# A change to a kernel

A Trainium2 kernel in Tile. Each change is traced through the code before it is run; then its result is given, and at the end why.

## The inputs

From the reference program:

~~~python
D_MODEL = 1024
BATCH = 1
SEQ = 256
DEPTH = 2
D_BRANCH = 512
M_HEADS = 4
M_HEAD_DIM = D_BRANCH // M_HEADS
M_CHUNK = 64
M_CONV = 4
R_BLOCKS = 8
R_BLOCK_DIM = D_BRANCH // R_BLOCKS
R_CONV = 4
R_C = 8.0
A_HEADS = 8
A_HEAD_DIM = D_BRANCH // A_HEADS
IDX_HEADS = 8
IDX_DIM = 64
TOPK_MAX = 256
Q_BLOCK = 128
ROPE_THETA = 10000.0
D_FF = 3 * D_MODEL
FFN_CONV = 3
EPS = 1e-6
IN_SPLITS = (
    2 * D_BRANCH,
    D_BRANCH,
    D_BRANCH,
    M_HEADS,
    M_HEADS,
    D_BRANCH,
    D_BRANCH,
    D_BRANCH,
    D_BRANCH,
    D_BRANCH,
    IDX_HEADS * IDX_DIM,
    IDX_DIM,
    IDX_HEADS,
    3 * D_MODEL,
)
N_IN = sum(IN_SPLITS)
DEPTH_2 = 1
D_MIX = 2 * D_MODEL
D_SSD = D_MIX // 2
D_SC = D_MIX - D_SSD
SSD_HEADDIM = 64
SSD_HEADS = D_SSD // SSD_HEADDIM
SSD_GROUPS = 4
SSD_HPG = SSD_HEADS // SSD_GROUPS
SSD_STATE = 128
SSD_CONV = 4
D_XBC = D_SSD + 2 * SSD_GROUPS * SSD_STATE
CHUNK = 128
SC_GROUPS = 16
SC_CONV = 3
N_META = 16
META_PAD = CHUNK - N_META
def setup_inputs(seed=0):
    out = dict(first_inputs(seed))
    for name, value in second_inputs(seed + 1).items():
        if name != "x":
            out[name + "_2"] = value
    return out
def setup_inputs(seed=0):
    import zlib
    import numpy as np
    out = dict(_drawn_inputs(seed))
    spreads = {}
    factors = {'mlstm_i_bias': 64.0,
     'rglru_b_a': 7.557,
     'rglru_b_x': 3.866,
     'ssd_norm_2': 10.044,
     'sc_norm_2': 11.072,
     'router_group_b_2': 24.818,
     'router_expert_b_2': 39.574,
     'norm_final_2': 8.067,
     'mlstm_conv_b': 2.917,
     'mlstm_norm': 2.784,
     'ssd_conv_b_2': 3.128,
     'norm_ffn_2': 7.451}
    for name, (base, spread) in spreads.items():
        noise = np.random.default_rng([zlib.crc32(name.encode()), seed]).standard_normal(out[name].shape)
        drawn = base * np.exp(spread * noise) if base else spread * noise
        out[name] = __import__('jax').numpy.asarray(drawn.astype(out[name].dtype))
    for name, factor in factors.items():
        out[name] = (out[name] * factor).astype(out[name].dtype)
    return out
~~~

## The kernel

This version passes the check below. Parts that the changes do not touch are left out, as marked.

~~~python
from contextlib import ExitStack
import concourse.bass as bass
import concourse.tile as tile
from concourse import mybir
from concourse._compat import with_exitstack
F32 = mybir.dt.float32
F32R = mybir.dt.float32r
I32 = mybir.dt.int32
BF16 = mybir.dt.bfloat16
AF = mybir.ActivationFunctionType
ALU = mybir.AluOpType
AX = mybir.AxisListType
# ... lines 13 to 19 left out
BIG = 1e30
# ... lines 21 to 27 left out
def tile_two_blocks(ctx: ExitStack, tc: tile.TileContext, I, out, dbg=None):
    nc = tc.nc
    V, S, G, PE = nc.vector, nc.scalar, nc.gpsimd, nc.tensor
# ... lines 31 to 74 left out
    with tc.tile_pool(name="ini", bufs=1) as ini:
# ... lines 76 to 97 left out
        V.tensor_scalar(ge, ji, 0.0, None, op0=ALU.is_ge)
        mask_t = c1p.tile([128, 256], F32, name="mask_t")
        V.tensor_scalar(mask_t, ge, 0.5, 2 * BIG, op0=ALU.subtract, op1=ALU.mult)
        vis = []
        for qt in range(2):
# ... lines 103 to 105 left out
            V.tensor_scalar(vq, le[:, :128 * (qt + 1)], 1.0, BIG, op0=ALU.subtract, op1=ALU.mult)
# ... lines 107 to 115 left out
    def split(hi, lo, src):
        S.activation(hi, src, AF.Copy)
        V.tensor_tensor(lo, src, hi.bitcast(F32), op=ALU.subtract)
    def split_rows(hl_, src, n):
        S.activation(hl_[0:n], src, AF.Copy)
        V.tensor_tensor(hl_[32:32 + n], src, hl_[0:n].bitcast(F32), op=ALU.subtract)
# ... lines 122 to 180 left out
        ps = bank()[:, :n1 - n0]
# ... lines 182 to 185 left out
        ps = [bank(), bank()]
# ... lines 187 to 235 left out
    def warm_root(f=AF.Ln):
        tc.keep_in_program_order(S.activation(warm, eps_c[:, 2:3], f))
# ... lines 238 to 242 left out
    def square_sum(ps, lo=NM, hi=TT2, g=None, fast=True):
        n = hi - lo
        sums = []
        def step(k):
            if k % 2 == 0:
                sums.append(sp.tile([128, 2, T], F32, name="sq", bufs=2)[:, :, :n])
            if g is not None:
                S.activation(sums[-1][:, k % 2], X[:, k, lo:hi], AF.Square, scale=g[:, k:k + 1])
# ... lines 251 to 260 left out
    def inv_root_cols(o, v, add=EPS / 4):
        q, z = (sp.tile([128, 2], F32, name=nm)[:, :v.shape[1]] for nm in ("cq", "cz"))
        S.activation(q, v, AF.Sqrt, bias=eps_c[:, 0:1])
        V.reciprocal(o, q)
        V.scalar_tensor_tensor(z, v, add, o, op0=ALU.add, op1=ALU.mult)
        V.tensor_tensor(z, z, q, op=ALU.add)
# ... lines 267 to 272 left out
    def inv_root(o, v, add=EPS / 4, bias=0):
        n = v.shape[1]
        q = sp.tile([128, T], F32, name="rq", bufs=1)[:v.shape[0], :n]
        S.activation(q, v, AF.Ln, bias=eps_c[:v.shape[0], bias:bias + 1])
        S.activation(q, q, AF.Exp, scale=-0.5)
        V.scalar_tensor_tensor(o, v, add, q, op0=ALU.add, op1=ALU.mult)
        V.tensor_tensor(o, o, q, op=ALU.mult)
        V.tensor_scalar(o, o, -0.25, 0.75, op0=ALU.mult, op1=ALU.add)
        V.tensor_tensor(o, o, q, op=ALU.mult)
# ... lines 282 to 292 left out
    class RawSplit:
        def __init__(self, g, before=0):
            self.g, self.lo = g, NM - before
            self.h, self.l = (raw8(F32R, T + before) for _ in range(2))
            if before:
                for dst, src in ((self.h, hh), (self.l, hl)):
                    S.activation(dst[:, :, :before], src[:, :, self.lo:NM].bitcast(F32), AF.Copy)
        def of(self, k, n0=NM, n1=TT2):
            return tuple(r[:, k, n0 - self.lo:n1 - self.lo] for r in (self.h, self.l))
        def __call__(self, p):
            with tc.high_priority(offset=URGENT):
                for k in (2 * p, 2 * p + 1):
                    h, l = self.of(k)
                    g = self.g[:, k:k + 1]
                    last = [S.activation(h, X[:, k, NM:], AF.Copy, scale=g),
                            V.scalar_tensor_tensor(l, X[:, k, NM:], g, h.bitcast(F32), op0=ALU.mult, op1=ALU.subtract)]
            return last
    def conv(o, ps, w, b, taps, n):
        if b is None:
            S.activation(o, ps, AF.Copy, scale=w(taps - 1))
        else:
            S.activation(o, ps, AF.Identity, bias=b, scale=w(taps - 1))
# ... lines 315 to 319 left out
        V.tensor_scalar(s, e, 2.0, None, op0=ALU.add)
        V.reciprocal(s, s)
        V.tensor_tensor(s, s, e, op=ALU.mult)
        V.tensor_tensor(s2, s, s, op=ALU.mult)
# ... lines 324 to 327 left out
        V.scalar_tensor_tensor(o, o, 2.0, s, op0=ALU.mult, op1=ALU.mult)
    def softplus(o, x, tmp):
        e, s, s2 = tmp
        V.tensor_scalar(e, x, -1.0, None, op0=ALU.mult)
        V.tensor_tensor(e, e, x, op=ALU.min)
        S.activation(e, e, AF.Exp)
        log1p_small(o, e, (s, s2))
        V.scalar_tensor_tensor(o, x, 0.0, o, op0=ALU.max, op1=ALU.add)
# ... lines 336 to 359 left out
    with ld_stack:
# ... lines 361 to 373 left out
        with tc.high_priority(offset=FIRST):
            def angles():
# ... lines 376 to 382 left out
                V.tensor_scalar(nrd, nrd, MAGIC, None, op0=ALU.subtract)
# ... lines 384 to 398 left out
            for q in range(2):
                for tt in range(2):
# ... lines 401 to 405 left out
                    copies.append(S.activation(xs, ps, AF.Copy) if tt else V.tensor_copy(xs, ps))
# ... lines 407 to 451 left out
    def block1(l):
# ... lines 453 to 455 left out
        def rope_into(dst, ps, c, s):
            n = ps.shape[1]
            sw = b1.tile([128, 2, T], F32, name="f2", bufs=6)[:, :n]
            for b in range(4):
                a = 32 * (b ^ 1)
                S.activation(sw[32 * b:32 * b + 32], ps[a:a + 32], AF.Copy)
# ... lines 462 to 487 left out
        ps = proj_few([(W, 5128, 64)], 64, NM, TT2, raw)
        rope_raw(kiT[:, None, :])(ps[:, None, :])
        ps = proj_few([(W, 5192, 8), (W, 2048, 8)], 16, NM, TT2, raw)
# ... lines 491 to 499 left out
        bias = []
        def index_chain():
            for qt in range(2):
                n = 128 * (qt + 1)
                acc = b1.tile([128, n], F32, name=f"acc{qt}")
                for hp in (0, 2):
                    for j in range(2):
# ... lines 507 to 512 left out
                        S.activation(rl, ps, AF.Relu, scale=0.125)
# ... lines 514 to 526 left out
                bq = b1.tile([128, n], F32, name=f"bias{qt}")
                V.tensor_scalar(bq, acc, -2e38, -BIG, op0=ALU.is_gt, op1=ALU.mult)
                V.tensor_tensor(bq, bq, vis[qt], op=ALU.add)
                bias.append(bq)
                dump(f"bias{l}{qt}", bq)
                yield
        def attention_chain():
            for qt, h0, nh in ((0, 0, 8), (1, 0, 4), (1, 4, 4)):
                while len(bias) <= qt:
# ... lines 536 to 539 left out
                for p in range(0, nh // 2, 2):
                    for j in range(2):
# ... lines 542 to 547 left out
                        V.scalar_tensor_tensor(sj[:, j, p:p + 2], ps, 0.125,
                                               bias[qt][:, None, :].to_broadcast([128, 2, n]),
# ... lines 550 to 554 left out
                for h in range(nh):
                    S.activation(s[:, h], s[:, h], AF.Exp, bias=nm[:, h:h + 1], accum_out=den[:, h:h + 1])
# ... lines 557 to 560 left out
                for h in range(hd, nh):
                    S.activation(s[:, h], s[:, h], AF.Copy, scale=den[:, h:h + 1])
                yield
                blocks = [(h, kt) for h in range(nh) for kt in range(qt + 1)]
                for q in range(2):
# ... lines 566 to 569 left out
                    S.activation(pt, ps, AF.Copy)
# ... lines 571 to 584 left out
        def gate_chain():
# ... lines 586 to 598 left out
            S.activation(lfi, ps, AF.Copy)
            V.tensor_tensor_scan(rows[:, 0], lfi[:, 0], zero[0:4].to_broadcast([4, T]), 0.0, op0=ALU.add, op1=ALU.add)
            V.tensor_tensor_scan(rows[:, 1], lfi[:, 0], lfi[:, 1], 0.0, op0=ALU.add, op1=ALU.max)
            V.tensor_tensor(rows[:, 2], lfi[:, 1], rows[:, 0], op=ALU.subtract)
            V.tensor_tensor(rows[:, 0], rows[:, 0], rows[:, 1], op=ALU.subtract)
# ... lines 604 to 612 left out
            S.activation(em, bm[:, :, 4:8], AF.Exp, scale=-1.0)
            yield
        def rglru_chain():
            for m in range(4):
# ... lines 617 to 621 left out
                S.activation(tr[:, 0], pg[:, 0], AF.Tanh, bias=rba[:, m:m + 1], scale=0.5)
                S.activation(tr[:, 1], pg[:, 1], AF.Tanh, bias=rbx[:, m:m + 1], scale=0.5)
                S.activation(ra[:, m], tr[:, 0], AF.Exp, bias=sc_n[:, m:m + 1], scale=sc_n[:, m:m + 1])
                S.activation(tr[:, 0], tr[:, 0], AF.Tanh, bias=sc_p[:, m:m + 1], scale=sc_p[:, m:m + 1])
# ... lines 626 to 638 left out
        def mlstm_chain():
# ... lines 640 to 642 left out
            for hp in range(2):
                Ps = []
                for j in range(2):
                    h = 2 * hp + j
                    ab = cbank()[:, :T]
                    PE.matmul(ab, lhsT=hot[:, h:h + 1].to_broadcast([64, 128]), rhs=rows2, start=True, stop=True)
                    e = b1.tile([128, 384], F32, name="f15", bufs=4)
                    V.scalar_tensor_tensor(e[:, 0:256], ab, bm[:, 0, h:h + 1], mask_t, op0=ALU.add, op1=ALU.min)
                    V.scalar_tensor_tensor(e[:, 256:384], ab[:, 128:256], bm[:, 1, h:h + 1], mask_t[:, :128],
                                           op0=ALU.add, op1=ALU.min)
                    S.activation(e, e, AF.Exp)
# ... lines 654 to 660 left out
                for tt in range(2):
# ... lines 662 to 669 left out
                    for j in range(2):
                        h = 2 * hp + j
                        S.activation(num[:, tt, h], pn[:, j, 0:128], AF.Copy, accum_out=mst[:, tt, 1, h:h + 1])
                    V.tensor_scalar(mst[:, tt, 1, hs], mst[:, tt, 1, hs], -1.0 / 128, None, op0=ALU.mult)
                    for j in range(2):
                        h = 2 * hp + j
                        sqm = b1.tile([128, 128], F32, name="sqm", bufs=2)
                        S.activation(sqm, num[:, tt, h], AF.Square, bias=mst[:, tt, 1, h:h + 1],
# ... lines 678 to 732 left out
        proj_tok(W, 4104, lambda tt, ps: S.activation(av[:, tt], ps, AF.Copy))
# ... lines 734 to 754 left out
        def mqk_done(c, ps):
            for j in range(2):
# ... lines 757 to 760 left out
                S.activation(th, y, AF.Tanh, scale=0.5)
# ... lines 762 to 766 left out
        proj_tok(W, 1024, lambda tt, ps: S.activation(
            vext[:, tt, :, 0:128], ps.rearrange("p (h v) -> p h v", h=4), AF.Copy))
        tick()
        og = f4([128, 4, T])
        def mo_done(c, ps):
            o = og[:, 2 * c:2 * c + 2]
            S.activation(o, ps, AF.Tanh, scale=0.5)
# ... lines 774 to 783 left out
        for n, i in enumerate((1, 2, 0)):
# ... lines 785 to 792 left out
            for mp in range(4):
                mg = mgs[mp // 2][:, 2 * (mp % 2):2 * (mp % 2) + 2]
                th = b1.tile([128, 2, T], F32, name="f2", bufs=6)
                proj(W, 5200 + 1024 * i + 256 * mp, lambda ps: S.activation(th, ps, AF.Tanh, scale=0.5))
# ... lines 797 to 810 left out
                if n == 2:
                    mh = b1.tile([128, 2, T], F32R, name="mh", bufs=2)
                    ml = b1.tile([128, 2, T], F32R, name="ml", bufs=2)
                    S.activation(mh, mg, AF.Copy, scale=0.5)
                    V.scalar_tensor_tensor(ml, mg, 0.5, mh.bitcast(F32), op0=ALU.mult, op1=ALU.subtract)
# ... lines 816 to 895 left out
        V.tensor_tensor(g_f1e, g_f1, g_f1, op=ALU.mult)
        V.tensor_scalar(g_f1e, g_f1e, EPS, None, op0=ALU.add)
# ... lines 898 to 902 left out
        V.tensor_scalar(g_f1e, g_f1e, 0.5, None, op0=ALU.mult)
        V.tensor_tensor(g12, P2["a"][0], P2["b"][0], op=ALU.mult)
        warm_root()
        ps = bank()[:, :NM]
# ... lines 907 to 911 left out
        scale_split(P2["a"][0], 0, NM)
        V.memset(rs[:, :NM], 1.0)
    prow2 = cp.tile([128, 2, 16], F32, name="prow2")
    Dcol = cp.tile([128, 8], F32, name="Dcol")
    g12 = cp.tile([128, 8], F32, name="g12")
    g_f1e = cp.tile([128, 8], F32, name="g_f1e")
    rbias = cp.tile([128, 20], F32, name="rbias")
    wr = cp.tile([128, KD, 20], F32, name="wr")
    before = cp.tile([128, 2, 128], BF16, name="before")
    down4 = cp.tile([128, 4], F32, name="down4")
    with c1:
        b1 = c1.enter_context(tc.tile_pool(name="b1", bufs=1, reuse_waits="tile"))
        fp = c1.enter_context(tc.tile_pool(name="fp", bufs=5, reuse_waits="tile"))
        def f5():
            return fp.tile([128, 4 * T], F32, name="f4")
        halves, fours = [], []
        def r4_():
            if not halves:
                w = raw8().rearrange("p k t -> p (k t)")
                halves.extend((w[:, :4 * T], w[:, 4 * TT2:4 * TT2 + 4 * T]))
            return halves.pop(0)
        def f4(shape):
            f = fours.pop(0)
            fours.append(f)
            return f().rearrange("p (a b c) -> p a b c", a=shape[1], b=shape[2]) if len(shape) == 4 else \
                f()[:, :shape[1] * shape[2]].rearrange("p (a b) -> p a b", a=shape[1])
        for l in range(2):
            block1(l)
            if "stop" in dbg and dbg["stop"] == l:
                return
    c2 = ExitStack()
    open_ring(ctx, "rb", 2, 0)
    bx = ctx.enter_context(tc.tile_pool(name="bx", bufs=1, reuse_waits="tile"))
    b2 = c2.enter_context(tc.tile_pool(name="b2", bufs=1, reuse_waits="tile"))
    W = I["w_in_2"][0]
    g_mix, scv, sbv, ssn, xcw, scn = P2["a"]
    g_f1, g_ffn = P2["b"]
    def roots():
        total()
        urgent(inv_root)(rs[:, NM:], st, EPS * EPS / 4, 1)
        tc.keep_in_program_order(S.activation(na, prow2[:, 1], AF.Exp))
    def residual():
        with tc.issue_after(z_ins[-1].ins):
            inv_root(s1, s1)
        for k in range(KD):
            V.scalar_tensor_tensor(X[:, k, NM:], X[:, k, NM:], g_f1[:, k:k + 1], s1, op0=ALU.mult, op1=ALU.mult)
        dump("xb1", X)
    warm_root()
    st = cbank()[:, :T]
    step, total = square_sum(st, g=g_f1e)
    na = b2.tile([128, 16], F32, name="na")
    s1 = b2.tile([128, T], F32, name="s1")
    Y = b2.tile([128, 16, T], F32, name="Y")
    dtp = b2.tile([128, 3, 16], F32, name="dtp")
    Ar = b2.tile([16, TT2], F32, name="Ar")
    Ak = b2.tile([128, 3, 16], F32, name="Ak")
    xdt = bx.tile([128, 3, D], F32, name="xdt")
    CB = b2.tile([128, 4, 416], F32, name="CB")
    tl = ((0, 128), (128, 256), (256, 272))
    def dt_chain(dts):
        ps = cbank()
        dt = b2.tile([128, 3, 16], F32, name="dt")
        V.memset(dt, 0.0)
        for i, (a, b) in enumerate(tl):
            PE.transpose(ps[:b - a, 16 * i:16 * i + 16], dts[:, a:b], ident[:16, :16])
        V.tensor_copy(dt[:, 0:2].rearrange("p a b -> p (a b)"), ps[:, 0:32])
        V.tensor_copy(dt[0:16, 2], ps[0:16, 32:48])
        V.tensor_tensor(dt, dt, prow2[:, 0:1].to_broadcast([128, 3, 16]), op=ALU.add)
        d3 = b2.tile([128, 3, 3, 16], F32, name="d3")
        softplus(dtp, dt, (d3[:, 0], d3[:, 1], d3[:, 2]))
        dA = b2.tile([128, 3, 16], F32, name="dA")
        V.scalar_tensor_tensor(dA, dtp, -1.0, na[:, None, :].to_broadcast([128, 3, 16]), op0=ALU.mult, op1=ALU.mult)
        yield
        yield
        ps = cbank()[0:16, :TT2]
        for i, (a, b) in enumerate(tl):
            PE.transpose(ps[:, a:b], dA[:b - a, i], ident[:b - a, :b - a])
        V.tensor_tensor_scan(Ar, ps, zero[0:16].to_broadcast([16, TT2]), 0.0, op0=ALU.add, op1=ALU.add)
        split_rows(rows2, Ar[:, NM:], 16)
        yield
        ps = cbank()
        for i, (a, b) in enumerate(tl):
            PE.transpose(ps[:b - a, 16 * i:16 * i + 16], Ar[:, a:b], ident[:16, :16])
        V.tensor_copy(Ak[:, 0:2].rearrange("p a b -> p (a b)"), ps[:, 0:32])
        V.tensor_copy(Ak[0:16, 2], ps[0:16, 32:48])
        yield
    def cb_chain():
        yield
        for g in range(4):
            ps = cbank()
# ... lines 1002 to 1009 stand in the diff
        for q in range(2):
            for i, (a, b) in enumerate(tl):
                ps = cbank()[:b - a]
                for m in range(4):
                    PE.transpose(ps[:, 128 * m:128 * m + 128], xs2[:, 4 * q + m, a:b], ident)
                V.tensor_tensor(xdt[:b - a, i, 512 * q:512 * q + 512].rearrange("p (h d) -> p h d", d=64),
                                ps.rearrange("p (h d) -> p h d", d=64),
                                dtp[:b - a, i, 8 * q:8 * q + 8][:, :, None].to_broadcast([b - a, 8, 64]), op=ALU.mult)
            yield
    def ssd_decay(m):
        es = []
        for h in (2 * m, 2 * m + 1):
# ... lines 1022 to 1035 stand in the diff
        return es
    def ssd_chain():
        es = ssd_decay(0)
        yield
        for m in range(8):
            nxt = ssd_decay(m + 1) if m < 7 else None
            po = cbank()[:, :T]
            for i, (a, b) in enumerate(tl):
                c0, q0 = (0, 256, 400)[i], (0, 112, 240)[i]
                for j in range(2):
                    h = 2 * m + j
                    PE.matmul(po[64 * j:64 * j + 64, q0:T], lhsT=xdt[:b - a, i, 64 * h:64 * h + 64],
                              rhs=es[j][:b - a, c0:c0 + T - q0], start=i == 0, stop=i == 2, skip_group_check=True)
            V.scalar_tensor_tensor(Y[:, m], xs2[:, m, NM:], Dcol[:, m:m + 1], po, op0=ALU.mult, op1=ALU.add)
            es = nxt
            yield
    def xbc_done(m, ps):
        y = b2.tile([128, TT2], F32, name="cy", bufs=3)
        conv(y, ps, lambda tap: scv[:, 16 * tap + m:16 * tap + m + 1], sbv[:, m:m + 1], 4, TT2)
        th = b2.tile([128, TT2], F32, name="cth", bufs=2)
        S.activation(th, y, AF.Tanh, scale=0.5)
        dst = xs2[:, m] if m < 8 else (B2[:, m - 8] if m < 12 else C2_[:, m - 12])
        V.scalar_tensor_tensor(dst, th, 1.0, y, op0=ALU.add, op1=ALU.mult)
    def xbc(c):
        proj(W, 1024 + 256 * c, lambda m, ps: xbc_done(2 * c + m, ps), 0, TT2, plain if c == 4 else None)
    held = []
    def sc_units(c):
        x = normed if c else raws["mix"].of
        gcs = [b2.tile([128, 258], F32, name="gc", bufs=3) for _ in range(2)]
        def c_done(m, ps):
            if c == 0:
                held.append(ps)
            elif c == 1:
                V.tensor_tensor(gcs[m], ps, rs[:, 14:], op=ALU.mult)
            else:
                S.activation(gcs[m], ps, AF.Copy)
        proj(W, 4112 + 256 * c, c_done, 14, TT2, (step, scaling(g12, 4, ahead=300), None, None)[c],
             raws["mix"].of if c < 2 else normed, cbank if c == 1 else bank)
        yield
        def h_done(m, ps):
            if c == 0 and len(held) < 4:
                held.append(ps)
                return
            gc = gcs[m]
            mm_ = 2 * c + m
            if c == 0:
                V.tensor_tensor(gc, held[m], rs[:, 14:], op=ALU.mult)
                V.tensor_tensor(gc, gc, rs[:, 14:], op=ALU.mult)
            V.tensor_tensor(gc, gc, ps, op=ALU.mult)
            y = Y[:, 8 + mm_]
            S.activation(y, gc[:, 2:258], AF.Copy, scale=xcw[:, 16 + mm_:17 + mm_])
            for j in (1, 2):
                V.scalar_tensor_tensor(y, gc[:, 2 - j:258 - j], xcw[:, 8 * (2 - j) + mm_:8 * (2 - j) + mm_ + 1], y,
                                       op0=ALU.mult, op1=ALU.add)
        proj(W, 5136 + 256 * c, h_done, 14, TT2, at_step(ROOT_AT, roots) if c == 0 else None, x)
        yield
        def b_done(ps):
            o = Y[:, 8 + 2 * c:10 + 2 * c]
            if c == 0:
                for m in range(2):
                    h_done(m, held[2 + m])
                V.tensor_tensor(o, o, rs[:, None, NM:].to_broadcast([128, 2, T]), op=ALU.mult)
            V.tensor_tensor(o, o, ps, op=ALU.mult)
        if c == 0:
            proj(W, 3088, b_done, per_k=scaling(g12, 0, ahead=300), x=x, bank=cbank)
        else:
            proj(W, 3088 + 256 * c, b_done)
        yield
    sc0, sc1 = sc_units(0), sc_units(1)
    for u in (sc0, sc0, sc0, sc1):
        next(u)
    BC, xs2 = raw8(), raw8()
    B2, C2_ = BC[:, 0:4], BC[:, 4:8]
    zw = b2.tile([128, 2, 64], F32, name="zw")
    tc.keep_in_program_order(V.memset(zw, 0.0))
    V.memset(zw[:, 0, 32:33], 1.0 / 256)
    V.memset(zw[0:64, 1, 32:33], 1.0 / 64)
    V.memset(zw[64:128, 1, 33:34], 1.0 / 64)
    m_a = b2.tile([128, 416], F32, name="m_a")
    ji2 = b2.tile([128, 416], I32, name="ji2")
# ... lines 1116 to 1123 stand in the diff
    step, total = square_sum(ps, fast=False)
    for k in range(KD):
        step(k)
    total()
    S.activation(s1, ps, AF.Copy)
    xbc(6)
    ps = proj_few([(W, 3072, 16)], 16, 0, TT2)
    dts = b2.tile([16, TT2], F32, name="dts")
    S.activation(dts, ps[0:16], AF.Copy)
    xbc(7)
    dtc = dt_chain(dts)
    chains.append(dtc)
    chains.append(cb_chain())
    for c in range(4):
        tick()
        xbc(c)
    xdc = xdt_chain()
    chains.append(xdc)
    for n, _ in enumerate(u for c in (1, 2, 3) for u in (sc1 if c == 1 else sc_units(c))):
        tick()
        if n == 1:
            finish(xdc)
            finish(dtc)
            ssc = ssd_chain()
            chains.append(ssc)
    hot64 = b2.tile([64, 1024], F32R, name="hot64")
    V.tensor_copy(hot64.rearrange("p (r c) -> p r c", c=64),
                  hot[:, 0:16].bitcast(F32)[:, :, None].to_broadcast([64, 16, 64]))
    epsg = b2.tile([32, 2], F32, name="epsg")
    V.memset(epsg[:, 0:1], EPS)
    V.memset(epsg[:, 1:2], 16 * EPS)
    def group_stat(ms, rg, ssd):
        st = bank()[0:32, :T]
        for i, m in enumerate(ms):
            sq = sp.tile([128, 2, T], F32, name="sq", bufs=2)[:, 0]
            S.activation(sq, Y[:, m], AF.Square)
            c = m // 2 if ssd else 2 * (m - 8)
            PE.matmul(st, lhsT=zw[:, 1 - ssd, 32 - c:64 - c], rhs=sq, start=i == 0, stop=i == len(ms) - 1)
        r = sp.tile([32, T], F32, name="rq", bufs=1)
        S.activation(r, st, AF.Sqrt, bias=epsg[:, ssd:ssd + 1])
        V.reciprocal(r, r)
        split_rows(rg, r, 32)
    def norm_out(p, n, rg):
        yh = b2.tile([128, 2, T], F32R, name="mh", bufs=2)
        yl = b2.tile([128, 2, T], F32R, name="ml", bufs=2)
        for j in range(2):
            m = 2 * p + j
            rb = bank()[:, :T]
            if m < 8:
                PE.matmul(rb, lhsT=hot[:, m // 2:m // 2 + 1].to_broadcast([64, 128]), rhs=rg, start=True, stop=True)
            else:
                PE.matmul(rb, lhsT=hot64[:, 128 * (m - 8):128 * (m - 8) + 128], rhs=rg, start=True, stop=True)
            g = ssn[:, m:m + 1] if m < 8 else scn[:, m - 8:m - 7]
            V.scalar_tensor_tensor(Y[:, m], Y[:, m], g, rb, op0=ALU.mult, op1=ALU.mult)
        split(yh, yl, Y[:, 2 * p:2 * p + 2])
        defer(down_step, acc, cols(I["w_out_2"][0], 0, D, 256 * p, 2), n == 0, n == 7, yh, yl, router_sums)
    router = {}
    def tokens(q):
        res = []
        for tt in range(2):
            ps = bank()
            for i in range(4):
                PE.transpose(ps[:, 128 * i:128 * i + 128], X[:, 4 * q + i, NM + 128 * tt:NM + 128 * tt + 128], ident)
            res.append(ps)
        return res
    def token_split(q, banks, uh, ul, keep=None):
        cs = slice(512 * q, 512 * q + 512)
        for tt, ps in enumerate(banks):
            split(uh[:, tt, cs], ul[:, tt, cs], ps)
            if keep is not None:
                S.activation(keep[:, tt, cs], ps, AF.Copy)
    def token_tiles():
        return tuple(raw8(F32R, T).rearrange("p (a k) t -> p a (k t)", a=2) for _ in range(2))
    def router_sums(p):
        if not router:
            ps = bank()
            router["pt"], router["st"] = ps[0:20, :T], ps[:, T:T + 2]
            router["u"] = token_tiles()
            t = bx.tile([128, 3, D], F32, name="xdt")
            router["x"], router["a"] = t[:, 0:2], [t[:, 2, 512 * i:512 * i + 512] for i in range(2)]
# ... lines 1204 to 1222 left out
    def z_done(c, ps):
        o = b2.tile([128, 2, T], F32, name="zs", bufs=2)
        z_ins.append(S.activation(o, ps, AF.Tanh, scale=0.5))
        V.scalar_tensor_tensor(o, o, 1.0, ps, op0=ALU.add, op1=ALU.mult)
        y = Y[:, 2 * c:2 * c + 2]
        V.tensor_tensor(y, y, o, op=ALU.mult)
# ... lines 1229 to 1269 left out
    S.activation(logits, router["pt"], AF.Copy)
# ... lines 1271 to 1294 left out
    ps = cbank()
# ... lines 1296 to 1304 left out
    V.tensor_scalar(far, rank, 128.0, 4096.0, op0=ALU.is_ge, op1=ALU.mult)
    V.tensor_tensor(column_of[:, 0], r1[:, 6], far, op=ALU.add)
    V.tensor_scalar(far, rank, 128.0, 4096.0, op0=ALU.is_lt, op1=ALU.mult)
    V.scalar_tensor_tensor(column_of[:, 1], r1[:, 6], -128.0, far, op0=ALU.add, op1=ALU.add)
    first.close()
    def router_rest():
        ps = bank()
# ... lines 1312 to 1315 left out
        V.tensor_tensor(r4[:, 0], gl, b4(r1[:, 0]), op=ALU.subtract)
        S.activation(r4[:, 0], r4[:, 0], AF.Exp)
# ... lines 1318 to 1332 left out
        V.tensor_tensor(r1[:, 4], r1[:, 3], r1[:, 2], op=ALU.subtract)
        S.activation(r1[:, 4], r1[:, 4], AF.Exp)
# ... lines 1335 to 1350 left out
    def groups_in(p):
# ... lines 1352 to 1363 left out
        for k in range(KD):
# ... lines 1365 to 1369 left out
            S.activation(xh[:, k], ps, AF.Copy, scale=g_ffn[:, k:k + 1])
            V.scalar_tensor_tensor(xl[:, k], ps, g_ffn[:, k:k + 1], xh[:, k].bitcast(F32), op0=ALU.mult, op1=ALU.subtract)
        return xh, xl, sel
    def group_weights(g, sel):
# ... lines 1374 to 1381 left out
        S.activation(selt, pt[:, :T], AF.Copy)
# ... lines 1383 to 1409 left out
    after = []
    last_sel = []
    def moe_pass(p):
# ... lines 1413 to 1417 left out
        for g in range(4):
# ... lines 1419 to 1422 left out
            for j in range(4):
# ... lines 1424 to 1448 left out
                S.activation(a, pg, AF.Silu, scale=cs[:, 4:5])
# ... lines 1450 to 1476 left out
    def last_norm():
        warm_root(AF.Sqrt)
        y = [b3.tile([128, D], F32, name=nm) for nm in ("yh", "yl")]
        for q in range(2):
            cs = slice(512 * q, 512 * q + 512)
            for tt in range(2):
                sq = next_a()
                S.activation(sq, xtok[:, tt, cs], AF.Square, scale=0.5 / 32, accum_out=fs[:, tt, q:q + 1])
# ... lines 1485 to 1487 left out
        for tt in range(2):
            for q in range(2):
                cs = slice(512 * q, 512 * q + 512)
                if q:
                    S.activation(y[tt][:, cs], y[tt][:, cs], AF.Copy, scale=rf[:, tt:tt + 1])
# ... lines 1493 to 1533 left out
~~~

## The check

Each version is built for the chip and then run in the instruction-level simulator with its race detector on. The run must end, and the outputs must be finite and agree with the reference within bounds. A version can fail by a data race, a semaphore race, a deadlock, NaN or inf, wrong values, a read of memory that it has not written, or a refusal by the build. The simulator fills memory that was never written with NaN and refuses most reads of bytes that still belong to an earlier tile. Tile gives a tile its slot at its first write; tiles of one tag take their slots in the order in which the code first writes them, while other ready work may be reordered; a deadlock over slots is found when the kernel is built.

## Change 1, to the kernel above

~~~diff
--- before.py
+++ after.py
@@ -1002,8 +1002,8 @@
             PE.matmul(ps[:, 0:256], lhsT=B2[:, g, 0:128], rhs=C2_[:, g, 16:272], start=True, stop=True)
             PE.matmul(ps[:, 256:400], lhsT=B2[:, g, 128:256], rhs=C2_[:, g, 128:272], start=True, stop=True)
             PE.matmul(ps[0:16, 400:416], lhsT=B2[:, g, 256:272], rhs=C2_[:, g, 256:272], start=True, stop=True)
-            S.activation(CB[:, g, 0:400], ps[:, 0:400], AF.Copy, scale=0.25)
-            S.activation(CB[0:16, g, 400:416], ps[0:16, 400:416], AF.Copy, scale=0.25)
+            V.tensor_tensor(CB[:, g, 0:400], ps[:, 0:400], m_a[:, 0:400], op=ALU.mult)
+            V.tensor_tensor(CB[0:16, g, 400:416], ps[0:16, 400:416], m_a[0:16, 400:416], op=ALU.mult)
             if g % 2:
                 yield
     def xdt_chain():
@@ -1022,14 +1022,11 @@
             ab = cbank()[:, :T]
             PE.matmul(ab, lhsT=hot[:, h:h + 1].to_broadcast([64, 128]), rhs=rows2, start=True, stop=True)
             e = b2.tile([128, 416], F32, name="se", bufs=4)
-            V.scalar_tensor_tensor(e[:, 0:256], ab, Ak[:, 0, h:h + 1], m_a[:, 0:256],
-                                   op0=ALU.subtract, op1=ALU.min)
-            V.scalar_tensor_tensor(e[:, 256:400], ab[:, 112:256], Ak[:, 1, h:h + 1], m_a[:, 256:400],
-                                   op0=ALU.subtract, op1=ALU.min)
-            V.scalar_tensor_tensor(e[0:16, 400:416], ab[0:16, 240:256], Ak[0:16, 2, h:h + 1],
-                                   m_a[0:16, 400:416], op0=ALU.subtract, op1=ALU.min)
-            S.activation(e[:, 0:400], e[:, 0:400], AF.Exp)
-            S.activation(e[0:16, 400:416], e[0:16, 400:416], AF.Exp)
+            S.activation(e[:, 0:256], ab, AF.Relu, bias=Ak[:, 0, h:h + 1], scale=-1.0)
+            S.activation(e[:, 256:400], ab[:, 112:256], AF.Relu, bias=Ak[:, 1, h:h + 1], scale=-1.0)
+            S.activation(e[0:16, 400:416], ab[0:16, 240:256], AF.Relu, bias=Ak[0:16, 2, h:h + 1], scale=-1.0)
+            S.activation(e[:, 0:400], e[:, 0:400], AF.Exp, scale=-1.0)
+            S.activation(e[0:16, 400:416], e[0:16, 400:416], AF.Exp, scale=-1.0)
             V.tensor_tensor(e[:, 0:400], e[:, 0:400], CB[:, h // 4, 0:400], op=ALU.mult)
             V.tensor_tensor(e[0:16, 400:416], e[0:16, 400:416], CB[0:16, h // 4, 400:416], op=ALU.mult)
             es.append(e)
@@ -1116,8 +1113,7 @@
     G.iota(ji2[:, 0:256], pattern=[[1, 256]], base=NM, channel_multiplier=-1)
     G.iota(ji2[:, 256:400], pattern=[[1, 144]], base=0, channel_multiplier=-1)
     G.iota(ji2[:, 400:416], pattern=[[1, 16]], base=0, channel_multiplier=-1)
-    tc.keep_in_program_order(V.tensor_scalar(m_a, ji2, 0.0, None, op0=ALU.is_ge))
-    V.tensor_scalar(m_a, m_a, 0.5, 2 * BIG, op0=ALU.subtract, op1=ALU.mult)
+    tc.keep_in_program_order(V.tensor_scalar(m_a, ji2, 0.0, 0.25, op0=ALU.is_ge, op1=ALU.mult))
     for c in (4, 5):
         xbc(c)
     ps = cbank()[:, :T]
~~~

### Trace

1. The diff, hunk by hunk.
 - `cb_chain`: the two ScalarE Copies with scale 0.25 from `ps` into `CB[:, g, 0:400]` and `CB[0:16, g, 400:416]` become VectorE multiplies by `m_a`.
 - `ssd_decay`: three VectorE subtract/min ops from PSUM `ab` into `e` (tag `se`, bufs=4) become ScalarE `Relu` with bias `Ak` and scale -1. The two `Exp` ops take scale -1.
 - Mask setup: `m_a` changes from two VectorE ops giving ±1e30 to one op giving 0.25 or 0. No tile, tag, shape or explicit semaphore is added.

2. Values of the mask. `tensor_scalar(m_a, ji2, 0.0, 0.25, op0=ALU.is_ge, op1=ALU.mult)` gives (ji2 >= 0) * 0.25.
 - Columns 0..255 come from base=NM=16: 16 + j - p. Partition 0 gives 16..271, all kept. Partition 127, j=0 gives -111, masked; it is first kept at j=111.
 - Columns 256..399 give j - p for j in 0..143. Columns 400..415 give j - p for j in 0..15.
 - Each iota covers 128 partitions, and 256+144+16 = 416, so the whole tile is written. An int32 input with fp32 output was already the form of this instruction. Differences of at most a few hundred are exact in the fp32 ALU.

3. Does this mask line up with `CB`? The matmul `lhsT=B2[:, g, 0:128], rhs=C2_[:, g, 16:272]` puts source s=p and target t=16+j in columns 0..255, so t-s = 16+j-p. The second has s=128+p and t=128+j, so t-s = j-p. The third has s=256+p and t=256+j, again j-p. All three match the iota bases.

4. Is the 0.25 applied exactly once? `xbc_done` writes `(tanh(y/2)+1)*y`, twice a SiLU, for both B and C, so their product needs 1/4. The old code took it from the Copy. The new code takes it from `m_a`, and `ssd_decay` no longer reads `m_a`. It is applied once.

5. The sign and range of the exponent. `Relu` computes max(-ab + Ak, 0), and the following `Exp` with scale -1 gives exp(-max(Ak-ab, 0)) = exp(min(ab-Ak, 0)). The Trainium skill's ScalarE page gives `func(scale * in + bias)` with a [128,1] pointer bias, so the operand order is right.
 - Where t >= s, is ab <= Ak? `dA = dtp * -1 * na`, with `na` from `Exp` and `dtp` from `softplus`, both non-negative. The scan `Ar` therefore does not increase, and ab-Ak <= 0 up to rounding. The clamp at zero changes only a rounding-size positive value, for instance on the diagonal.
 - Where t < s, ab-Ak is non-negative and the clamp gives exp(0)=1. The later `V.tensor_tensor(e, e, CB)` multiplies by a CB that is exactly zero there, and 1*0 = 0.

6. Could 0 meet an inf or NaN? Without the clamp, exp(ab-Ak) with t far before s could overflow and inf*0 would be NaN. `AF.Relu` sits before `Exp`, so the exponential lies in [0,1]. The other product is finite B·C times 0: `xbc(4)` to `xbc(7)` fill B2 and C2_ over all 272 columns before the matmuls, and m_a is finite. Large positive Relu results give exp near 0, as intended. No non-finite route appears.

7. Head mapping and partial regions. For m=0, h=0 and 1, `CB[:, h // 4]` reads g=0. For m=4, h=8 and 9 read g=2. For m=7, h=14 and 15 read g=3. The four groups are masked identically.
 - The tail uses `e[0:16, 400:416]` everywhere, and the matmul reads `es[j][:b - a, c0:c0 + T - q0]` with b-a=16, c0=400, q0=240, so 16 rows by 16 columns. Rows 16..127 of that tail are never read.
 - `ab[:, 112:256]` has 144 columns for 256..399, and `ab[0:16, 240:256]` has 16 columns. The shapes agree.
 - `Ak[:, 0:2]` covers all partitions and `Ak[0:16, 2]` covers the third bias. Every bias read is written by the two copies in `dt_chain`.

8. Is every byte of `ps` read in `cb_chain` written? The first two matmuls have 128 stationary columns and cover partitions 0..127, columns 0..399. The third covers partitions 0..15, columns 400..415. The two reads use just those areas. The three groups with `start=True` share a bank but each is one matmul, so no accumulation is lost to cleared bits.

9. Operand legality. `V.tensor_tensor(CB.., ps.., m_a..)` has one PSUM input and one SBUF input, within the Trainium skill's PSUM limit of one PSUM tensor for VectorE. The start partitions are all 0. Output is fp32 in SBUF. The Relu reads fp32 PSUM with an SBUF pointer bias, and ScalarE may read PSUM. Relu is a filler function in every table set, so alternating it with Exp adds no missing function.

10. New reader of `m_a`: is it written before the first read? `m_a` is written once, before `chains.append(cb_chain())`, and `cb_chain` takes its reads only when a later `tick` advances it. Tile records a RAW edge from the mask write to each `V.tensor_tensor`. An omitted second in-place write cannot be overtaken, since none is left. The iota writes to `ji2` come from GpSimd and feed the same tracked write.

11. PSUM and SBUF hand-overs. The consumer of `ab` moves from VectorE to ScalarE; the consumer of `ps` moves the other way. Each `cbank()` result is its own tile, released after its tracked readers, so the next matmul into the slot waits on the new engine. CB is now written and read by VectorE, and those accesses are tracked as a RAW as well, so the same-engine stale read warned about is covered by Tile's wait.

12. Could the `se` slots cycle? At the start `ssd_decay(0)` takes two. At m=0, `ssd_decay(1)` takes two more before the matmuls that consume the first two. At m=1, `ssd_decay(2)` takes the slots whose matmuls for m=0 were already written in the code. At m=7 none is taken. Four slots suffice. The first write of each is now a ScalarE Relu, in the same code order, and the matmuls that free the old slots depend on earlier Exp and VectorE products, never on this Relu. No cycle closes.

13. The ordering wrapper on the mask. `tc.keep_in_program_order(...)` still wraps the first write of `m_a`, and its inputs are only the three earlier iotas. The removed second op was unwrapped and had no other reader than the decay. Nothing waited on it separately.

14. Precision. The affine step of Relu is one fp32 fused operation, at least as good as the former subtract. Multiplication by 0.25 is exact. For kept entries the Exp argument equals the old one except for the harmless clamp.

15. Weighing. Step 2 to step 7 show the same kept terms and exact zeros elsewhere; step 10 to step 13 leave no unordered access or slot cycle. The riskiest new accesses are the unmasked exponent, closed by `AF.Relu` before `Exp`, and the earlier read of `m_a` in `cb_chain`, closed by the single mask write before `chains.append(cb_chain())`. The left-out lines could hold another reader of `m_a`, but none is printed. The forecast is a pass.

Verdict before the run: it passes the check (chance of passing: 93 in 100).

### Result

The version passed the check.

## Why change 1 passed

A near version produced NaN or inf:

~~~text
NonfiniteError: dt.float32@big_13054_set+112:[[512, 128], [1, 144]]_acted has 1554 nonfinite elements, 8.430989583333332%
~~~

From that version to this one:

~~~diff
--- before.py
+++ after.py
@@ -993,6 +993,6 @@
         for i, (a, b) in enumerate(tl):
             PE.transpose(ps[:b - a, 16 * i:16 * i + 16], Ar[:, a:b], ident[:16, :16])
-        V.tensor_scalar(Ak[:, 0:2].rearrange("p a b -> p (a b)"), ps[:, 0:32], -1.0, None, op0=ALU.mult)
-        V.tensor_scalar(Ak[0:16, 2], ps[0:16, 32:48], -1.0, None, op0=ALU.mult)
+        V.tensor_copy(Ak[:, 0:2].rearrange("p a b -> p (a b)"), ps[:, 0:32])
+        V.tensor_copy(Ak[0:16, 2], ps[0:16, 32:48])
         yield
     def cb_chain():
@@ -1023,10 +1023,11 @@
             PE.matmul(ab, lhsT=hot[:, h:h + 1].to_broadcast([64, 128]), rhs=rows2, start=True, stop=True)
             e = b2.tile([128, 416], F32, name="se", bufs=4)
-            S.activation(e[:, 0:256], ab, AF.Exp, bias=Ak[:, 0, h:h + 1])
-            S.activation(e[:, 256:400], ab[:, 112:256], AF.Exp, bias=Ak[:, 1, h:h + 1])
-            S.activation(e[0:16, 400:416], ab[0:16, 240:256], AF.Exp, bias=Ak[0:16, 2, h:h + 1])
-            V.scalar_tensor_tensor(e[:, 0:400], e[:, 0:400], BIG, CB[:, h // 4, 0:400], op0=ALU.min, op1=ALU.mult)
-            V.scalar_tensor_tensor(e[0:16, 400:416], e[0:16, 400:416], BIG, CB[0:16, h // 4, 400:416],
-                                   op0=ALU.min, op1=ALU.mult)
+            S.activation(e[:, 0:256], ab, AF.Relu, bias=Ak[:, 0, h:h + 1], scale=-1.0)
+            S.activation(e[:, 256:400], ab[:, 112:256], AF.Relu, bias=Ak[:, 1, h:h + 1], scale=-1.0)
+            S.activation(e[0:16, 400:416], ab[0:16, 240:256], AF.Relu, bias=Ak[0:16, 2, h:h + 1], scale=-1.0)
+            S.activation(e[:, 0:400], e[:, 0:400], AF.Exp, scale=-1.0)
+            S.activation(e[0:16, 400:416], e[0:16, 400:416], AF.Exp, scale=-1.0)
+            V.tensor_tensor(e[:, 0:400], e[:, 0:400], CB[:, h // 4, 0:400], op=ALU.mult)
+            V.tensor_tensor(e[0:16, 400:416], e[0:16, 400:416], CB[0:16, h // 4, 400:416], op=ALU.mult)
             es.append(e)
         return es
~~~

The mask moved behind the exponential: `m_a` now holds 0.25 or 0 and is multiplied into `CB`, so nothing masks the exponent itself. For a target before its source, ab minus `Ak` is non-negative, because `Ar` is a running sum of non-positive `dA`, and it can be large. The place that could break is therefore `Exp` on the masked entries.

The line that keeps it right is `S.activation(e[:, 256:400], ab[:, 112:256], AF.Relu, bias=Ak[:, 1, h:h + 1], scale=-1.0)` with its two siblings. It gives max(Ak - ab, 0), and `Exp` with `scale=-1.0` then stays within 0 to 1. The zero in `CB` removes those entries, while kept entries are unchanged up to rounding.

The near version negated `Ak` and ran `Exp` directly on ab plus that bias, with `min` against `BIG` only afterwards. The message shows a 128 by 144 pattern at offset 112, marked `_acted`; that is likely the activation reading `ab[:, 112:256]`. 1554 of 18432 values is 8.43%. The later `min` did not help, since the activation's own result was already non-finite. That the activation result itself is checked comes from the message; the affine form before the function comes from the Trainium skill's ScalarE page. The `Ak` sign change only matches the new `scale=-1.0`.

On a chip. No chip run of this version is shown, and a pass in the simulator leaves that open.

The trace in hindsight. The forecast was right. Steps 5 and 6 decided it: the clamp before `Exp` bounds the masked entries, and a finite number times 0 is 0. Step 6 foresaw the overflow that the near version met, though there the message names what is likely the activation, before any product with `CB`. Step 10 on when `tick` advances `cb_chain`, and step 11 on `cbank()` giving separate tiles, rested on left-out lines; the pass settles both only for the simulator. Step 15 left open another reader of `m_a` in left-out lines; the pass shows no harm from one.

To carry over. When a mask moves from before an exponential to a multiplication after it, check that the exponent of every masked entry is bounded before the exponential runs; a `min` applied afterwards comes too late for this check.
